# A change to a kernel

A Trainium2 kernel in raw Bass. Each change is traced through the code before it is run; then its result is given, and at the end why.

## The inputs

From the reference program:

~~~python
D_MODEL = 1024
BATCH = 1
SEQ = 512
DEPTH = 1
DEC_BATCH = 8
DEC_SEQ = 8
PAST_LEN = 2048
PAGE_SIZE = 128
SSM_WIDTH = D_MODEL // 2
SSM_GROUP = 16
SSM_GROUPS = SSM_WIDTH // SSM_GROUP
SSM_STATE = 64
DT_MIN = 0.001
DT_MAX = 0.1
SWA_HEADS = 8
SWA_KV_HEADS = 2
SWA_REP = SWA_HEADS // SWA_KV_HEADS
SWA_HEAD_DIM = 64
SWA_WIDTH = SWA_HEADS * SWA_HEAD_DIM
SWA_KV_WIDTH = SWA_KV_HEADS * SWA_HEAD_DIM
WINDOW = 128
REL_BUCKETS = 32
REL_MAX_DIST = 128
MEM_TOKENS = 256
MEM_HEADS = 4
MEM_HEAD_DIM = 128
MEM_WIDTH = MEM_HEADS * MEM_HEAD_DIM
N_BRANCHES = 3
IN_SPLITS = (SSM_WIDTH, SWA_WIDTH, SWA_KV_WIDTH, SWA_KV_WIDTH, MEM_WIDTH)
IN_COLS = sum(IN_SPLITS) + N_BRANCHES * D_MODEL
N_EXPERT_GROUPS = 4
EXPERTS_PER_GROUP = 8
N_EXPERTS = N_EXPERT_GROUPS * EXPERTS_PER_GROUP
TOP_K_IN_GROUP = 2
D_EXPERT = D_MODEL // 4
EPS = 1e-6
NEG_INF = -1e30
kernel_name = 'hybrid_s5_swa_sink_memx_hmoe_step'
~~~

The reference program's inputs, by name, type and shape:

~~~text
x_prompt: float32 [1, 512, 1024]
x_sample: float32 [8, 8, 1024]
cache_swa_k: float32 [1, 8, 128, 2, 64]
cache_swa_v: float32 [1, 8, 128, 2, 64]
state_ssm_re: float32 [1, 8, 32, 64]
state_ssm_im: float32 [1, 8, 32, 64]
cache_mem_k: float32 [1, 8, 256, 4, 128]
cache_mem_v: float32 [1, 8, 256, 4, 128]
mem_prompt: float32 [1, 256, 1024]
norm1_g: float32 [1, 1024]
w_in: float32 [1, 1024, 4864]
lam_re: float32 [1, 32, 64]
lam_im: float32 [1, 32, 64]
log_dt: float32 [1, 32]
bm_re: float32 [1, 32, 64, 16]
bm_im: float32 [1, 32, 64, 16]
cm_re: float32 [1, 32, 16, 64]
cm_im: float32 [1, 32, 16, 64]
d_skip: float32 [1, 512]
w_glu: float32 [1, 512, 512]
b_glu: float32 [1, 512]
sinks: float32 [1, 8]
rel_table: float32 [32, 8]
mem_norm_g: float32 [1, 1024]
w_mem_kv: float32 [1, 1024, 1024]
w_br_ssm: float32 [1, 512, 1024]
w_br_swa: float32 [1, 512, 1024]
w_br_mem: float32 [1, 512, 1024]
w_out: float32 [1, 1024, 1024]
norm2_g: float32 [1, 1024]
w_rg: float32 [1, 1024, 4]
b_rg: float32 [1, 4]
w_rexp: float32 [1, 1024, 32]
b_rexp: float32 [1, 32]
w_e_gate: float32 [1, 32, 1024, 256]
w_e_up: float32 [1, 32, 1024, 256]
w_e_down: float32 [1, 32, 256, 1024]
final_norm_g: float32 [1024]
~~~

## The kernel

This version passes the check below. Parts that the changes do not touch are left out, as marked.

~~~python
from contextlib import ExitStack
import concourse.bass as bass
from concourse import mybir
F32 = mybir.dt.float32
F32R = mybir.dt.float32r
U32 = mybir.dt.uint32
I32 = mybir.dt.int32
ALU = mybir.AluOpType
ACT = mybir.ActivationFunctionType
AX = mybir.AxisListType.X
P = 128
D = 1024
KT = D // P
NP_, NB, NQ = 512, 8, 8
T = NP_ + NB * NQ
TT = 5
ROWS = [128, 128, 128, 128, 64]
WROWS, WTOK = [64, 128, 128, 128, 128], [512, 0, 128, 256, 384]
TH = T // 2
G, CH, ST = 32, 16, 64
# ... lines 21 to 33 left out
WB = 2048
NBLOCKS = 35
RING = 4
# ... lines 37 to 42 left out
O_Z = 17408
O_O = 19712
# ... lines 45 to 50 left out
O_RS, O_EPS, O_KTS = 30784, 30800, 30816
# ... lines 52 to 54 left out
O_PW = 32608
O_A = 34336
O_XH = O_A + 18688
WORDS = O_XH + 6 * T + TH
DMA_SCRATCH = 2048
REGIONS = [(0, O_TH), (O_TH, O_H7), (O_H7, O_A), (O_A, O_XH), (O_XH, WORDS)]
# ... lines 61 to 65 left out
A_VT, A_Y, A_UC, A_TAIL = O_A, O_A + 4096, O_A + 8704, O_A + 12800
A_US = A_TAIL
A_KS = A_TAIL + 4096
A_S = A_TAIL
SLOTS = PC + NB + 1 + NB
A_ZERO = A_TAIL + 5184
A_UP = A_TAIL
A_XR = [O_A + 1024 * t for t in range(4)] + [O_A + 8704]
O_XG, O_DG = O_O, O_UG
A_MK, A_MV = O_A, O_A + 2048
A_MKV, A_KMT, A_SB, A_SKT = O_A + 4096, O_A + 6144, O_A + 7168, O_A + 7444
A_SC, A_PT, A_BI, A_SV, A_SVN = O_A + 8532, O_A + 10580, O_A + 12628, O_A + 14676, O_A + 15700
A_QZ, A_QS, A_SEL = O_A + 16724, O_A + 17748, O_A + 18004
A_THG = O_A + 8704
O_QM = O_O + 2304
A_WG = [O_W + 2048, O_W + 4096, O_A + 4096, O_A + 6144, O_A + 10240]
A_OSH, A_OMH = O_Z, O_A + 10240
def x_high(kt, half):
    if kt < 6 or (kt == 6 and half == 0):
        return O_XH + kt * T + half * TH
    return O_SM + (kt * 2 + half - 13) * TH
X_PARTS = [(O_XH + kt * T, kt * T, T) for kt in range(6)]
X_PARTS += [(O_XH + 6 * T, 6 * T, TH), (O_SM, 6 * T + TH, TH), (O_SM + TH, 7 * T, T)]
XS = [f"x{part}" for part in range(len(X_PARTS))]
EARLY_HI = {3: O_UG, 4: O_A, 5: O_A + 2048, 6: O_UG, 7: O_A + 10752, 8: O_Z + 256, 9: O_A + 8704, 10: O_A + 10752, 11: O_Z + 256, 12: O_O}
def raw_at(b):
    return {NBLOCKS - 2: O_A + 8192, NBLOCKS - 1: O_A + 12544}.get(b, O_W + (b % RING) * WB)
HI_AT = {("p", 0): A_SV, ("p", 1): O_A + 2048, ("g", 3): A_BI, ("g", 4): O_A, ("g", 5): O_UG,
         ("p", 2): O_A + 4096, ("g", 6): O_A, ("g", 7): O_A + 2048, ("p", 3): O_A + 6144,
         ("w", 0): O_A, ("w", 1): O_A + 2048, ("w", 2): O_A + 4096, ("w", 3): O_A + 6144}
SUM_AT = {1: (24320, 24832, 25344, 25856), 2: tuple(O_A + at for at in (16640, 17152, 17664, 18176)),
          3: (28928, 29440, 27648, 28160), 4: (29952, 30816, 26624, 27136)}
# ... lines 98 to 104 stand in the diff
    return SUM_AT[t][2 * (kt // 4) + high] + kt % 4 * 128
def sample_at(kt):
    return (26368, 28672)[kt // 4] + kt % 4 * NB * NQ
def of_sums(whats):
    return [part for w in whats for part in ([w + (k,) for k in range(3)] if isinstance(w, tuple) and w[0] == "m" else [w])]
HIGHS, LOWS = of_sums(HIGHS), of_sums(LOWS)
M_X2 = O_X
M_X2T = O_X + 2048
# ... lines 113 to 117 left out
M_JUNK = O_A + 14400
# ... lines 119 to 122 left out
SLOTS_E = [straight(a) for a in (raw_at(NBLOCKS - 6), O_XH, O_A + 14592, raw_at(NBLOCKS - 5), 22272, O_A + 10240, O_SM)]
SLOTS_E += [[(O_XH + 2048, ((1, 1536),), 0, 1536), (26368, ((2304, 2), (1, 256)), 1536, 512)]]
SLOTS_E += [straight(24320), straight(O_A + 16640), [(27648, ((1280, 2), (1, 1024)), 0, 2048)]]
SLOTS_E += [straight(a) for b in (0, 2) for a in (raw_at(NBLOCKS - 4 + b), raw_at(NBLOCKS - 3 + b), HI_AT["w", b], HI_AT["w", b + 1])]
# ... lines 127 to 160 left out
R_GX, R_GE, R_EP, R_EM, R_ED = _take(TT), _take(4 * TT), _take(32), _take(8 * TT), _take(TT)
R_EK, R_M, R_MC = _take(2 * TT), _take(32 * TT), _take(32 * TT)
R_MK = O_KT + 3 * NP_
R_TM = O_PW + 1024
R_SIDE = R_TM + 192
R_SEL = [O_X + 4096 + 128 * t for t in range(4)] + [R_SIDE]
# ... lines 167 to 171 left out
R_EV, R_TB = _take(256), _take(64)
# ... lines 173 to 184 left out
def plan_jobs():
    jobs = [f"u{t}" for t in range(TT - 1)] + ["rsb", "u4"] + [f"kv{t}" for t in range(TT)]
    jobs += ["q0", "kT"] + [f"q{m}" for m in range(1, 4)] + ["g00", "g01"] + [f"K{i}" for i in range(2)] + ["g02", "g03"]
    jobs += [f"VT{i}" for i in range(4)] + [f"U{i}" for i in range(4)] + [f"B{i}" for i in range(4)]
    jobs += [f"g0{d}" for d in range(4, 8)] + [f"qm{m}" for m in range(4)] + [f"Y{i}" for i in range(4)]
    jobs += [f"g{j}" for j in range(EARLY)]
    jobs += [f"Z{i}" for i in range(4)] + [f"mm{i}" for i in range(4)] + ["kmT"]
    jobs += [f"G{m}" for m in range(4)]
    n = len(UNITS)
# ... lines 194 to 202 stand in the diff
    for t in range(1, TT):
        if t == 1:
            jobs += ["w01", "w11", "x2T0", "w21", "lg0", "w31", "rk0"]
            continue
        jobs += [f"x2T{t - 1}", f"w0{t}", f"tb{t - 2}", f"lg{t - 1}", f"w2{t}", f"rk{t - 1}"]
    jobs += ["x2T4", "xs", "tb3", "lg4", "rk4", "xs2", "tb4", "cnt"]
# ... lines 209 to 214 stand in the diff
    PIECES += [f"p{_j}"] + ([f"g{_j + 3}a", f"g{_j + 3}b"] if _j + 3 < 16 else [])
FILL = [2, 1, 1, 1, 1, 1, 1, 1, 1, 1, 2, 1, 4, 4, 4, 4]
def pieces_at(step):
    first = sum(FILL[:step])
    return PIECES[first:first + FILL[step]] if step < len(FILL) else PIECES[first:]
def piece_block(piece):
    kind, n = piece[0], int(piece[1:].rstrip("ab"))
    return kind, n // (2 if kind == "g" else 4)
# ... lines 223 to 229 left out
def block_index(block):
    if block[0] == "w":
        return NBLOCKS - 4 + block[1]
    return NBLOCKS - 4 - len(BRANCH_BLOCKS) + BRANCH_BLOCKS.index(block)
# ... lines 234 to 238 left out
def loads_to(b):
    return sum(not is_high_only(n) for n in range(b % RING, b + 1, RING))
# ... lines 241 to 249 left out
def build(nc, small, ssm, h0, xT, x, memT, mem, wstream, wexp, bias, sbias, skT, sv, mkT, mv, cache_k, cache_v,
# ... lines 251 to 253 left out
    kvs_d = nc.dram_tensor("kv_sample", [64, 256], F32)
# ... lines 255 to 263 left out
    with ExitStack() as ctx:
# ... lines 265 to 273 left out
        def at(off, *dims, p0=0, pn=P):
            return view(sb, off, dims, p0, pn)
        def r32(off, n):
            return view(sr, off, ((1, n),))
        def pat(i, off, *dims, p0=0, pn=P):
            return bass.AP(ps[i], p0 * 1024 + off, [[1024, pn]] + [[s, n] for s, n in dims])
        ident = at(O_ID, (1, 128))
        ps_ready = sem("ps_ready")
        ps_free = [sem(f"ps_free{i}") for i in range(4)]
        vec_step, act_step = sem("vec_step"), sem("act_step")
        w_ready = [sem(f"w_ready{i}") for i in range(RING)]
        w_used = sem("w_used")
        ld = {n: sem("ld_" + n) for n in ("small", "ssm", "const", "h0", "memT", "mem", "bias", "samp", "svn", "uc", "T",
# ... lines 287 to 298 left out
        yc_sb, gelu_in, gelu_th, zc_ready, z_sb = sem("yc_sb"), sem("gelu_in"), sem("gelu_th"), sem("zc_ready"), sem("z_sb")
        qm_sb, memn, mkv_sb, kmT_sb, thg_sb, zz_ready = (sem(n) for n in (
# ... lines 301 to 310 left out
        hi_ready, lo_ready, sel0_ready = sem("hi_ready"), sem("lo_ready"), sem("sel0_ready")
# ... lines 312 to 328 left out
        def pair(job):
            return J[job] % 4
        def filled(eng, job):
            eng.wait_ge(ps_ready, J[job] + 1)
# ... lines 333 to 344 left out
        class Chain:
            def __init__(self, eng, step):
                self.eng, self.step, self.count, self.last = eng, step, {}, None
            def do(self, ins, to=None, value=None):
                to = self.step if to is None else to
                ins.then_inc(to, 1)
                self.count[id(to)] = self.count.get(id(to), 0) + 1
                self.last = (to, self.count[id(to)] if value is None else value)
            def free(self, ins, job):
                self.do(ins, ps_free[pair(job)], free_count(job))
            def settle(self):
                self.eng.wait_ge(*self.last)
        @block.sync
        def _(sp):
# ... lines 359 to 364 left out
            first_block(3).then_inc(w_ready[0], 16)
            sp.dma_start(at(O_W + WB, (1, WB)), wstream[1]).then_inc(w_ready[1], 16)
# ... lines 367 to 370 left out
            sp.dma_start(at(O_W + 2 * WB, (1, WB)), wstream[2]).then_inc(w_ready[2], 16)
            sp.dma_start(at(O_TH, (1, 2048)), ssm).then_inc(ld["ssm"], 16)
            sp.dma_start(at(O_W + 3 * WB, (1, WB)), wstream[3]).then_inc(w_ready[3], 16)
            data = RING
            for b in range(RING, NBLOCKS - 2):
                if not is_high_only(b):
                    sp.wait_ge(w_used, b + 1 - RING)
                    sp.dma_start(at(O_W + b % RING * WB, (1, WB)), wstream[data]).then_inc(w_ready[b % RING], 16)
                    data += 1
            for b in (NBLOCKS - 2, NBLOCKS - 1):
                sp.wait_ge(w_ready[b % RING], 16 * (loads_to(b) - 1))
                filled(sp, f"O{len(UNITS) - 1}" if b == NBLOCKS - 2 else last_piece(("g", 7)))
                sp.dma_start(at(raw_at(b), (1, WB)), wstream[data + b - (NBLOCKS - 2)]).then_inc(w_ready[b % RING], 16)
# ... lines 384 to 423 left out
            def load_gain():
                sp.dma_start(at(M_GF, (1, D)), bass.AP(rows.tensor, rows.offset + D, [[0, P], [1, D]])).then_inc(ld["gf"], 16)
# ... lines 426 to 457 left out
        def _(pe):
            blocks_taken = [0]
            def take(job):
                if J[job] >= 4:
                    pe.wait_ge(ps_free[pair(job)], J[job] // 4)
            def weights():
                b = blocks_taken[0]
                blocks_taken[0] += 1
                if not is_high_only(b):
                    pe.wait_ge(w_ready[b % RING], 16 * loads_to(b))
                return raw_at(b)
            owed = []
            def signed(ins):
                if owed:
                    ins.then_inc(*owed.pop(0))
# ... lines 473 to 475 left out
            def three(out, w_hi, w_lo, x_hi, x_lo, start, stop, n=TH, steps=None):
                hi, lo = ((n, 1), (n, 1)) if steps is None else ((s, 2) for s in steps)
                x_hi, x_lo = view(sr, x_hi, (hi, (1, n))), view(sr, x_lo, (lo, (1, n)))
                mm(out, r32(w_hi, 128), x_hi, start=start, stop=False)
                mm(out, r32(w_hi, 128), x_lo, start=False, stop=False)
                return mm(out, r32(w_lo, 128), x_hi, start=False, stop=stop)
            def turn_tile(*a):
                return signed(nc.tensor.transpose(*a))
            def columns(job, w, wstep, src, kts):
                take(job)
                p = pair(job)
                for half in range(2):
                    for kt in range(kts):
                        last = mm(pat(p, half * 512, (1, TH)), at(w + kt * wstep, (1, 128)),
                                  at(src + kt * T + half * TH, (1, TH)), start=(kt == 0), stop=(kt == kts - 1))
                return last
# ... lines 492 to 498 left out
            def split_block(jobs, between=None):
                b = blocks_taken[0]
                w = weights()
                pe.wait_ge(lo_ready, LOWS.index(b) + 1)
                for i, job in enumerate(jobs):
                    split_columns(job, EARLY_HI[b] + i * 128, w + i * 128).then_inc(ps_ready, 1)
# ... lines 505 to 538 left out
            for t in range(4):
                rows_of(f"u{t}", 256, wu[1], 256, 256, O_XG, t).then_inc(ps_ready, 1)
# ... lines 541 to 546 left out
            last.then_inc(ps_ready, 1)
            take("u4")
            side_by_side("u4", sample_x, [(wu[0], 256), (wu[1], 256)]).then_inc(ps_ready, 1)
            owed.append((w_used, 2))
            w = weights()
            for t in range(TT - 1):
                take(f"kv{t}")
                rows_of(f"kv{t}", 0, w, 256, 256, O_XG, t).then_inc(ps_ready, 1)
            take("kv4")
            side_by_side("kv4", sample_x, [(w, 128), (w + 128, 128)]).then_inc(ps_ready, 1)
            owed.append((w_used, 1))
            pe.wait_ge(ld["const"], 16)
            def turn_keys():
# ... lines 560 to 564 left out
                last.then_inc(ps_ready, 1)
            pe.wait_ge(lo_ready, LOWS.index(XS[-1]) + 1)
# ... lines 567 to 570 left out
            for i in range(2):
# ... lines 572 to 577 left out
                last.then_inc(ps_ready, 1)
            split_block(["g02", "g03"])
            pe.wait_ge(ssm_built, 2)
            for i in range(4):
# ... lines 582 to 585 left out
                last.then_inc(ps_ready, 1)
            for i in range(4):
# ... lines 588 to 593 left out
                last.then_inc(ps_ready, 1)
            for i in range(4):
# ... lines 596 to 602 left out
                last.then_inc(ps_ready, 1)
# ... lines 604 to 607 left out
            pe.wait_ge(ld["T"], 16 * L)
            pe.wait_ge(scanned, 1)
            for i in range(4):
# ... lines 611 to 616 left out
                last.then_inc(ps_ready, 1)
            for j in range(0, EARLY, 2):
                split_block([f"g{j}", f"g{j + 1}"])
            for i in range(4):
                pe.wait_ge(zc_ready, i + 1)
                take(f"Z{i}")
# ... lines 623 to 625 left out
                last.then_inc(ps_ready, 1)
            for i in range(4):
                w = weights()
                take(f"mm{i}")
                pe.wait_ge(lo_ready, LOWS.index(f"mm{i}") + 1)
                for t in range(2):
                    for kt in range(KT):
                        mo = kt * MEM + t * 128
                        last = three(pat(pair(f"mm{i}"), t * 512, (1, 256)), A_MKH + mo, A_MK + mo, A_MMH[i] + kt * 256, w + kt * 256,
                                     kt == 0, kt == KT - 1, 256)
                last.then_inc(ps_ready, 1)
                owed.append((w_used, 1))
            pe.wait_ge(mkv_sb, 2)
            take("kmT")
            for h in range(MH):
                for t in range(2):
# ... lines 642 to 651 stand in the diff
                take(f"S{n}")
                p = pair(f"S{n}")
                if kind == "w":
                    k0, kn = (a - 1, 256) if a else (0, 128)
                    for pair_ in range(2):
                        for side in range(2):
                            keys = O_KT if side == b else O_KTS
                            last = mm(pat(p, side * 512 + pair_ * 256, (1, kn)),
# ... lines 660 to 665 left out
                elif kind == "ws":
                    pe.wait_ge(ld["samp"], 48)
                    pe.wait_ge(qz_ready, 2)
                    for bb in range(NB):
# ... lines 670 to 681 left out
                last.then_inc(ps_ready, 1)
            def turn(n):
# ... lines 684 to 701 left out
                last.then_inc(ps_ready, 1)
            def outputs(n):
# ... lines 704 to 720 left out
                elif kind == "ws":
                    pe.wait_ge(ld["svn"], 32)
# ... lines 723 to 740 left out
                last.then_inc(ps_ready, 1)
            def rotate(n):
                pe.wait_ge(sel_ready, SAMPLE.index(n) + 1)
# ... lines 744 to 746 left out
                last.then_inc(ps_ready, 1)
# ... lines 748 to 755 left out
            def piece(name):
                kind, n, blk = name[0], int(name[1:].rstrip("ab")), piece_block(name)
                if blk not in held:
                    held[blk] = weights()
                    if ("h", blk[1]) in BRANCH_BLOCKS and kind == "g":
                        held["h", blk[1]] = weights()
                w = held[blk]
                if kind != "c":
                    pe.wait_ge(lo_ready, LOWS.index(blk) + 1)
                    wh = high_at(blk)
                if kind == "g":
                    half = "ab".index(name[-1])
                    take(name)
                    for kt in range(KT):
                        wo, xo = (n % 2) * 128 + kt * 256, kt * T + half * TH
                        last = three(pat(pair(name), 0, (1, TH)), wh + wo, w + wo, x_high(kt, half), O_X + xo, kt == 0, kt == KT - 1)
                elif kind == "c":
                    if name == "c0":
                        pe.wait_ge(zz_ready, 1)
                    last = columns(name, w + (n % 4) * 512, 128, O_Z, 4)
                else:
                    if name == "p0":
                        pe.wait_ge(lo_ready, LOWS.index("os") + 1)
                    if name == "p8":
                        pe.wait_ge(lo_ready, LOWS.index("om") + 1)
                    take(name)
                    for half in range(2):
                        for kt in range(4):
                            wo, xo = (n % 4) * 512 + kt * 128, kt * T + half * TH
                            last = three(pat(pair(name), half * 512, (1, TH)), wh + wo, w + wo,
                                         (A_OSH if n < 8 else A_OMH) + xo, O_O + n // 8 * 2304 + xo, kt == 0, kt == 3)
                last.then_inc(ps_ready, 1)
                pieces_left.pop(0)
                done = 0
                for b in list(held):
                    if any(piece_block(q) == owner(b) for q in pieces_left):
                        break
                    del held[b]
                    done += 1
                if done:
                    owed.append((w_used, done))
            scores(0)
            for n in range(n_units + 1):
                here = pieces_at(n)
# ... lines 800 to 805 stand in the diff
                if n - 2 in SAMPLE:
                    rotate(n - 2)
                for q in here:
                    piece(q)
                if n < n_units:
                    turn(n)
            for q in pieces_at(n_units + 1):
                piece(q)
            def turn_norm(t):
                R = WROWS[t]
                pe.wait_ge(h_ready, 4 * (t + 1))
                take(f"x2T{t}")
# ... lines 818 to 820 left out
                last.then_inc(ps_ready, 1)
            def logits(t):
# ... lines 823 to 830 left out
                last.then_inc(ps_ready, 1)
            def ranks(t):
# ... lines 833 to 839 left out
                last.then_inc(ps_ready, 1)
            def table(t):
# ... lines 842 to 850 left out
                last.then_inc(ps_ready, 1)
            w_out = [None] * 4
            for b in (0, 2):
                w_out[b], w_out[b + 1] = weights(), weights()
                take(f"w{b}0")
                side_by_side(f"w{b}0", sample_at, [(w_out[b], 256), (w_out[b + 1], 256)]).then_inc(ps_ready, 1)
            for b in range(4):
                job = f"w{b}1"
                take(job)
                pe.wait_ge(lo_ready, LOWS.index(("w", b)) + 1)
# ... lines 861 to 863 left out
                last.then_inc(ps_ready, 1)
# ... lines 865 to 869 left out
            for t in range(2, TT):
                for b in (0, 2):
# ... lines 872 to 879 left out
                    last.then_inc(ps_ready, 1)
# ... lines 881 to 886 left out
            def first_rows(t):
# ... lines 888 to 897 left out
                if t in (0, 3):
                    last.then_inc(ps_ready, 1)
# ... lines 900 to 910 left out
            mm(pat(pair("cnt"), 0, (1, 32)), at(O_ONE, (1, 128)), at(R_MC + (TT - 1) * 32, (1, 32)),
               start=True, stop=True).then_inc(ps_ready, 1)
# ... lines 913 to 1018 left out
            def picked_on_seed(t):
                pe.wait_ge(seeded, list(SEEDED).index(t) + 1)
# ... lines 1021 to 1063 left out
        def _(act):
            c = Chain(act, act_step)
            fn = nc.scalar.activation
            act.dma_start(at(O_SM + S_IN, (1, N_SMALL)), small).then_inc(ld["small"], 16)
# ... lines 1068 to 1071 left out
            act.dma_start(at(O_ID, (1, 128)), const[:, 0:128]).then_inc(ld["const"], 16)
            act.wait_ge(ld["small"], 16)
# ... lines 1074 to 1084 left out
            fn(at(O_RS, (1, TT)), at(O_RS, (1, TT)), ACT.Sqrt, scale=1.0 / D, bias=at(O_EPS, (1, 1))).then_inc(root_ready, 1)
# ... lines 1086 to 1090 left out
            def copy_sides(job, dst, n, to):
                filled(act, job)
                for i in range(2):
                    ins = fn(at(dst + i * n, (1, n), pn=64), pat(pair(job), 0, (1, n), p0=64 * i, pn=64), ACT.Copy,
                             scale=at(O_RS + 4, (1, 1), p0=64 * i, pn=64))
# ... lines 1096 to 1100 left out
            def high_x(part):
                dst, src, n = X_PARTS[part]
                fn(r32(dst, n), at(O_X + src, (1, n)), ACT.Copy).then_inc(hi_ready, 1)
            def early_high(b):
                act.wait_ge(w_ready[b % RING], 16 * loads_to(b))
                fn(r32(EARLY_HI[b], WB), at(raw_at(b), (1, WB)), ACT.Copy).then_inc(hi_ready, 1)
            act.wait_ge(rs_ready, 1)
            for t in range(TT - 1):
                R = ROWS[t]
                copy_out(f"u{t}", at(A_US + t * 512, (1, 512), pn=R), pat(pair(f"u{t}"), 0, (1, 512), pn=R), u_sb,
                         scale=at(O_RS + t, (1, 1), pn=R))
# ... lines 1112 to 1116 left out
            for part in range(7):
                act.wait_ge(xn_ready, part + 1)
                high_x(part)
            for t in range(TT - 1):
                R = ROWS[t]
                copy_out(f"kv{t}", at(O_KV + t * 256, (1, 256), pn=R), pat(pair(f"kv{t}"), 0, (1, 256), pn=R), kv_sb,
                         scale=at(O_RS + t, (1, 1), pn=R))
                if t == 0:
                    act.wait_ge(lo_ready, 1)
# ... lines 1126 to 1176 left out
            for i in range(4):
# ... lines 1178 to 1180 left out
                fn(at(A_GL + (i % 2) * 1024, (1, 1024), pn=NC), at(A_GL + (i % 2) * 1024, (1, 1024), pn=NC), ACT.Tanh,
                   scale=0.7978845608028654).then_inc(gelu_th, 1)
            def high_weights(block):
                b = block_index(block)
                act.wait_ge(w_ready[b % RING], 16 * loads_to(b))
                if block == ("g", 2):
                    act.wait_ge(w_used, b + 2 - RING)
                fn(r32(high_at(block), 2048), at(raw_at(b), (1, WB)), ACT.Copy).then_inc(hi_ready, 1)
            def high_memory(i):
                b = MEM_BLOCK + i
                act.wait_ge(w_ready[b % RING], 16 * loads_to(b))
                fn(r32(A_MMH[i], WB), at(raw_at(b), (1, WB)), ACT.Copy).then_inc(hi_ready, 1)
            early_gate(1)
            act.wait_ge(memn, 1)
            fn(r32(A_MKH, 2048), at(A_MK, (1, 2048)), ACT.Copy).then_inc(hi_ready, 1)
# ... lines 1196 to 1200 left out
            for i in range(4):
                filled(act, f"Z{i}")
                for half in range(2):
                    ins = fn(at(O_Z + i * T + half * 4, (1, 4), (L, NC)), pat(pair(f"Z{i}"), half * 512, (NC, 4), (1, NC)),
                             ACT.Copy, scale=0.5)
                    if half:
                        c.free(ins, f"Z{i}")
# ... lines 1208 to 1210 left out
                act.sem_inc(z_sb, 1)
# ... lines 1212 to 1214 left out
            filled(act, "mm0")
            high_memory(2)
            act.wait_ge(ld["mem"], 16)
            for t in range(2):
                act.wait_ge(squares, TT + t)
                fn(at(A_MKV, (1, D)), at(A_MV + t * D, (1, D)), ACT.Square, accum_out=at(O_RS + 8 + t, (1, 1))).then_inc(squares, 1)
            act.wait_ge(squares, TT + 2)
            fn(at(O_RS + 8, (1, 2)), at(O_RS + 8, (1, 2)), ACT.Sqrt, scale=1.0 / D, bias=at(O_EPS, (1, 1))).then_inc(root_ready, 1)
            act.wait_ge(rs_ready, 2)
            for i in range(4):
                filled(act, f"mm{i}")
                c.do(fn(at(A_MKV + i * 256, (1, 256)), pat(pair(f"mm{i}"), 0, (1, 256)), ACT.Copy, scale=at(O_RS + 8, (1, 1))))
                copy_out(f"mm{i}", at(A_MKV + 1024 + i * 256, (1, 256)), pat(pair(f"mm{i}"), 512, (1, 256)), mkv_sb,
# ... lines 1228 to 1233 stand in the diff
            for m in range(4):
                filled(act, f"G{m}")
                c.free(fn(at(A_THG + m * T, (TH, 2), (1, TH)), pat(pair(f"G{m}"), 0, (512, 2), (1, TH)), ACT.Tanh, scale=0.5,
                          bias=at(O_SM + S_BG + m, (1, 1))), f"G{m}")
            act.wait_ge(*c.last)
            act.sem_inc(thg_sb, 1)
            def stat(n, k):
                return O_SM + S_ST + (n % 2) * 28 + 4 * k
            def exponentials(n):
                kind, a, b = UNITS[n]
                act.wait_ge(stat_ready, n + 1)
                sc = A_SC + (n % 2) * 1024
                if n >= 2:
                    filled(act, f"T{n - 2}")
# ... lines 1248 to 1253 left out
                else:
                    for m in range(4 if kind == "m" else 1):
                        ins = fn(at(sc + m * 256, (1, 256)), pat(pair(f"S{n}"), m * 256, (1, 256)), ACT.Exp, scale=MEM_SCALE,
# ... lines 1257 to 1259 left out
                    c.free(ins, f"S{n}")
# ... lines 1261 to 1311 left out
            def high(dst, src, n):
                fn(r32(dst, n), at(src, (1, n)), ACT.Copy).then_inc(hi_ready, 1)
            def high_sum(d):
                act.wait_ge(gate_used, 9 + d)
                for tiles in SUM_PARTS:
# ... lines 1317 to 1322 left out
                    ins.then_inc(hi_ready, 1)
# ... lines 1324 to 1391 left out
            for t in range(TT):
# ... lines 1393 to 1406 left out
                fn(ss, ss, ACT.Sqrt, scale=1.0 / D, bias=at(O_EPS, (1, 1), pn=R)).then_inc(rt_ready, 1)
# ... lines 1408 to 1410 left out
            fn(last, last, ACT.Copy, scale=at(R_SS + 4, (1, 1), pn=WROWS[4])).then_inc(x2_ready, 1)
# ... lines 1412 to 1414 left out
            def rows_turned(i):
                act.wait_ge(xt_ps, i + 1)
                wait_pos(act, gu_ps, i)
                fn(at(M_XGT, (1, 1024)), pat(0, 0, (1, 1024)), ACT.Copy).then_inc(xT_sb, 1)
            def hidden_turned(i):
                act.wait_ge(hT_ps, i + 1)
                wait_pos(act, y_ps, i)
                fn(at(M_HT, (1, 256)), pat(2, 0, (1, 256)), ACT.Copy).then_inc(hT_sb, 1)
# ... lines 1423 to 1440 left out
            for half in range(2):
                act.wait_ge(*((y_ps, NPAIR) if half else (y_half, 1)))
                fn(r32(L_HI + half * 512, 512), pat(3, half * 512, (1, 512)), ACT.Copy, scale=at(L_W, (1, 1))).then_inc(y_hi, 1)
# ... lines 1444 to 1446 left out
            for n, t in enumerate(ORDER):
                R = WROWS[t]
                ss = at(R_SS + 8 + t, (1, 1), pn=R)
                act.wait_ge(*((y_sum, 1) if t == 2 else (more_ps, SUMMED.index(t) + 1)))
# ... lines 1451 to 1453 left out
                fn(ss, ss, ACT.Sqrt, scale=1.0 / D, bias=at(O_EPS, (1, 1), pn=R)).then_inc(rootf, 1)
        @block.vector
        def _(dve):
# ... lines 1457 to 1469 left out
            dve.wait_ge(ld["small"], 16)
# ... lines 1471 to 1489 left out
            dve.wait_ge(ld["const"], 16)
# ... lines 1491 to 1533 left out
            for kt in range(KT):
                ins = v.tensor_tensor(at(O_X + kt * T, (1, T)), at(O_XG + kt * T, (1, T)), pat(pair("rsb"), 0, (1, T)), ALU.mult)
# ... lines 1536 to 1540 left out
            def low_x(part):
                hi, src, n = X_PARTS[part]
                dve.wait_ge(hi_ready, HIGHS.index(f"x{part}") + 1)
                v.tensor_tensor(r32(O_X + src, n), at(O_X + src, (1, n)), r32(hi, n).bitcast(F32), ALU.subtract).then_inc(lo_ready, 1)
            def early_low(b):
                dve.wait_ge(hi_ready, HIGHS.index(b) + 1)
                v.tensor_tensor(r32(raw_at(b), WB), at(raw_at(b), (1, WB)), r32(EARLY_HI[b], WB).bitcast(F32),
                                ALU.subtract).then_inc(lo_ready, 1)
            dve.wait_ge(ld["ssm"], 16)
# ... lines 1550 to 1568 left out
            for hf in range(2):
# ... lines 1570 to 1578 left out
                ins = v.tensor_tensor(at(A_Y + g0 * 144, (1, 2304)), at(A_Y + g0 * 144, (1, 2304)), at(tmp, (1, 2304)), ALU.add)
# ... lines 1580 to 1585 left out
            for hf in range(2):
# ... lines 1587 to 1594 left out
                ins = v.tensor_tensor(at(O_O + g0 * 128, (1, 2048)), at(O_O + g0 * 128, (1, 2048)), at(tmp, (1, 2048)), ALU.add)
# ... lines 1596 to 1600 left out
            dve.wait_ge(ld["const"], 16)
# ... lines 1602 to 1605 left out
            dve.wait_ge(ld["uc"], 16)
# ... lines 1607 to 1645 left out
            CS = SLOTS * G
# ... lines 1647 to 1660 left out
            def inside(j):
                before, here = ((A_S + n * G, (CS, 2), (8 * G, 8), (1, G)) for n in (j - 1, j))
# ... lines 1663 to 1672 left out
            def carry(k, n):
# ... lines 1674 to 1679 left out
                here = at(A_S + 8 * k * G, (8 * G, n), (G, 7), (1, G))
# ... lines 1681 to 1691 left out
            dve.wait_ge(ld["h0"], 16)
# ... lines 1693 to 1706 left out
            def gelu_end(i):
# ... lines 1708 to 1710 left out
                c.settle()
# ... lines 1712 to 1718 left out
            dve.wait_ge(ld["memT"], 16)
            c.do(v.tensor_tensor(at(A_MK, (MEM, KT), (1, MEM)), at(A_MK, (MEM, KT), (1, MEM)),
                                 at(O_SM + S_GM, (1, KT), (0, MEM)), ALU.mult), memn)
            def low_memory(what, src, hi):
                dve.wait_ge(hi_ready, HIGHS.index(what) + 1)
                v.tensor_tensor(r32(src, 2048), at(src, (1, 2048)), r32(hi, 2048).bitcast(F32), ALU.subtract).then_inc(lo_ready, 1)
            low_memory("mk", A_MK, A_MKH)
            for i in range(3):
                low_memory(f"mm{i}", raw_at(MEM_BLOCK + i), A_MMH[i])
# ... lines 1728 to 1733 stand in the diff
            dve.wait_ge(cleared, 16)
            op(v.memset(at(A_QZ, (1, 1024)), 0.0), False)
            dve.wait_ge(q_sb, 4)
            dve.wait_ge(qm_sb, 4)
            c.settle()
            for kv in range(2):
                for side in range(2):
                    op(v.tensor_copy(at(A_QS + 8 * side, (32, NB), (16, 2), (1, NQ), p0=64 * kv, pn=64),
                                     at(O_Q + 2 * kv * T + 512, (NQ, NB), (T, 2), (1, NQ), p0=64 * side, pn=64)), False)
# ... lines 1743 to 1752 stand in the diff
                kind, a, b = UNITS[n]
                filled(dve, f"S{n}")
                if n >= 2:
                    filled(dve, f"T{n - 2}")
                p, sc = pair(f"S{n}"), A_SC + (n % 2) * 1024
                if kind in ("w", "ws"):
                    if kind == "w":
                        keys, k0 = (256, 0) if a else (128, 128)
# ... lines 1761 to 1763 left out
                        if n == 0:
                            dve.wait_ge(ld["bias"], 16)
                        c.free(v.scalar_tensor_tensor(sc_v, ps_v, SWA_SCALE, bias_v, ALU.mult, ALU.add), f"S{n}")
                    else:
# ... lines 1768 to 1770 left out
                        for kv in range(2):
                            ins = v.scalar_tensor_tensor(at(sc + kv * 512, (256, 2), (1, keys)),
# ... lines 1773 to 1787 left out
            def divide(n):
                kind, a, b = UNITS[n]
                if kind in ("w", "ws"):
                    dve.wait_ge(exp_ready, SWA.index(n) + 1)
# ... lines 1792 to 1823 left out
            def piece(name):
                kind, n = name[0], int(name[1:])
                filled(dve, name)
                d = n % 8
                m0 = at(O_TH + d * T, (1, T))
                gate = O_TH + d * T if kind == "c" else gate_slot(n)
                if kind == "p":
                    dve.wait_ge(gate_sb, n + 1)
                g2 = at(gate, (TH, 2), (1, TH))
                c.free(v.scalar_tensor_tensor(g2, g2, 1.0, pat(pair(name), 0, (512, 2), (1, TH)), ALU.add, ALU.mult), name)
                if kind == "p":
                    c.settle()
                    if n < 8:
                        c.do(v.scalar_tensor_tensor(m0, m0, 0.5, at(gate, (1, T)), ALU.mult, ALU.add), gate_used)
                    else:
                        c.do(v.tensor_tensor(at(O_TH + d * T, (1, NP_)), at(O_TH + d * T, (1, NP_)), at(gate, (1, NP_)), ALU.add))
                        c.do(v.tensor_tensor(at(sample_at(d), (1, NB * NQ)), at(O_TH + d * T + NP_, (1, NB * NQ)),
                                             at(gate + NP_, (1, NB * NQ)), ALU.add), gate_used)
            def low(what, src, hi, n):
                k = HIGHS.index(what) + 1
                dve.wait_ge(hi_ready, k)
                v.tensor_tensor(r32(src, n), at(src, (1, n)), r32(hi, n).bitcast(F32), ALU.subtract).then_inc(lo_ready, 1)
            def low_weights(block):
                low(block, raw_at(block_index(block)), high_at(block), WB)
            def low_sum(d):
                for k, tiles in enumerate(SUM_PARTS):
                    src = O_TH + d * T + WTOK[tiles[0]]
                    dve.wait_ge(hi_ready, HIGHS.index(("m", d, k)) + 1)
                    if len(tiles) == 1:
                        lo, x, hi = r32(sum_at(tiles[0], d, 0), 128), at(src, (1, 128)), r32(sum_at(tiles[0], d, 1), 128)
                    else:
                        (lo, hi), x = ([sum_at(t, d, h) for t in tiles] for h in (0, 1)), at(src, (128, 2), (1, 128))
                        lo, hi = (view(sr, a, ((b - a, 2), (1, 128))) for a, b in (lo, hi))
                    v.tensor_tensor(lo, x, hi.bitcast(F32), ALU.subtract).then_inc(lo_ready, 1)
            n_units = len(UNITS)
            maxima(0)
            for n in range(n_units + 2):
                if n + 1 < n_units:
# ... lines 1862 to 1867 stand in the diff
                    low("os", O_O, A_OSH, 2304)
                if n == 10:
                    low_weights(("p", 0))
                if n == 15:
                    low("om", O_O + 2304, A_OMH, 2304)
                    low_weights(("p", 2))
                for q in pieces_at(n):
                    if q[0] != "g":
                        piece(q)
# ... lines 1877 to 1933 left out
            def choose(t):
                R, lg, gm, ix = WROWS[t], R_LG + 40 * t, R_GM + 8 * t, R_IX + 8 * t
                em, gx, mk = R_EM + 8 * t, R_GX + t, R_MK + 32 * t
# ... lines 1937 to 1958 left out
                if t:
                    ins = v.tensor_tensor(mc, at(R_MC + 32 * (t - 1), (1, 32)), at(R_M + 32 * t, (1, 32)), ALU.add)
# ... lines 1961 to 1963 left out
            def place_rows(t):
                R, mk = WROWS[t], R_MK + 32 * t
# ... lines 1966 to 1972 left out
            def select_first(t):
                R, mk, sel, tmp = WROWS[t], R_MK + 32 * t, R_SEL[t], R_SIDE + 128
# ... lines 1975 to 1993 left out
            def add_table(t):
                filled(dve, f"tb{t}")
                tb, part = at(R_TB, (1, 32)), pat(pair(f"tb{t}"), 0, (1, 32))
# ... lines 1997 to 2013 left out
            dve.wait_ge(ld["wr"], 16)
            c.do(v.tensor_tensor(at(M_WR, (40, KT), (1, 40)), at(M_WR, (40, KT), (1, 40)), at(M_GT, (1, KT), (0, 40)),
                                 ALU.mult), wr_ready)
            dve.wait_ge(ld["rows"], 32)
# ... lines 2018 to 2131 left out
            def seed(t):
                R = WROWS[t]
                dve.wait_ge(opened, list(SEEDED).index(t) + 1)
                c.do(v.scalar_tensor_tensor(pat(PICKED[t], 0, (1, D), pn=R), at(A_WG[t] + D, (1, D), pn=R),
                                            at(R_W1 + t, (1, 1), pn=R), at(A_WG[t], (1, D), pn=R), ALU.mult, ALU.add), seeded)
            def low_rows(half):
                dve.wait_ge(y_hi, half + 1)
                v.scalar_tensor_tensor(r32(L_LO + half * 512, 512), pat(3, half * 512, (1, 512)), at(L_W, (1, 1)),
                                       r32(L_HI + half * 512, 512).bitcast(F32), ALU.mult, ALU.subtract).then_inc(y_lo, 1)
# ... lines 2141 to 2147 left out
            with dve.If(overflow(dve) > 0):
# ... lines 2149 to 2169 left out
                for dst, n in ((L_HI, 1024), (L_LO, 1024), (L_SEL, 640)):
                    v.memset(r32(dst, n).bitcast(F32), 0.0).then_inc(y_lo, 1)
                dve.wait_ge(ld["gf"], 32)
# ... lines 2173 to 2177 left out
            def combine(t):
                R = WROWS[t]
                rows_in(dve, t)
                dve.wait_ge(more_ps, SUMMED.index(t) + 1)
                c.do(v.scalar_tensor_tensor(at(H_AT[t], (1, D), pn=R), at(A_WG[t] + D, (1, D), pn=R), at(R_W1 + t, (1, 1), pn=R),
                                            pat(PICKED[t], 0, (1, D), pn=R), ALU.mult, ALU.add), y_sum)
            def finish(t):
# ... lines 2185 to 2187 left out
                dve.wait_ge(rootf, ORDER.index(t) + 1)
                if t == ORDER[0]:
                    dve.wait_ge(ld["gf"], 16)
# ... lines 2191 to 2203 left out
        def _(pool):
# ... lines 2205 to 2216 left out
            pool.dma_start(at(A_UC, (1, 4096), pn=NC), u_d[:, :].rearrange("(c j) f -> c (j f)", j=L)).then_inc(ld["uc"], 16)
            pool.wait_ge(kv_sb, TT)
            pool.dma_start(kvs_d[:, :], at(O_KV + 4 * 256, (1, 256), pn=64)).then_inc(kvs_out, 16)
# ... lines 2220 to 2227 left out
            pool.dma_start(at(A_S + 64 * G, (SLOTS * G, 2), (1, NB * G)), h0).then_inc(ld["h0"], 16)
            filled(pool, "B3")
            for s in range(L):
                pool.dma_start(at(A_VT, (128, G), (1, 128), p0=CH * s, pn=CH),
                               k_d[:, :, 112 - CH * s:240 - CH * s].rearrange("g h c -> h g c")).then_inc(ld["T"], 16)
# ... lines 2233 to 2235 left out
            filled(pool, "Y3")
            pool.dma_start(at(A_MK, (1, KT * MEM)), memT).then_inc(ld["memT"], 16)
            pool.dma_start(at(A_MV, (D, 2), (1, D)), mem.rearrange("(t p) d -> p t d", p=P)).then_inc(ld["mem"], 16)
            pool.wait_ge(kvs_out, 16)
            pool.dma_start(at(A_SKT, (136, NB), (1, 128)), skT[:, :, :]).then_inc(ld["samp"], 16)
            pool.dma_start(at(A_SB, (1, 276)), sbias).then_inc(ld["samp"], 16)
            pool.wait_ge(kT_sb, 1)
            pool.dma_start(at(A_SKT + 128, (136, NB), (1, NQ)), at(O_KT + 512, (NQ, NB), (1, NQ))).then_inc(ld["samp"], 16)
            pool.wait_ge(zc_ready, 4)
            filled(pool, "mm3")
            pool.dma_start(at(A_BI, (1, 2048)), bias).then_inc(ld["bias"], 16)
            pool.dma_start(at(A_SV, (1, 1024)), sv).then_inc(ld["svn"], 16)
            pool.wait_ge(ld["svn"], 16)
            pool.dma_start(at(A_SVN, (128, NB), (1, 128), pn=NQ),
                           kvs_d[:, 128:256].rearrange("(b q) f -> q b f", q=NQ)).then_inc(ld["svn"], 16)
            store(out_sk[:, 0:120, :], cache_k[:, 8:128, :])
            store(out_sv[:, 0:120, :], cache_v[:, 8:128, :])
            store(out_sk[:, 120:128, :], kvs_d[:, 0:128].rearrange("(b q) f -> b q f", q=NQ))
            store(out_sv[:, 120:128, :], kvs_d[:, 128:256].rearrange("(b q) f -> b q f", q=NQ))
            pool.wait_ge(mkv_sb, 4)
# ... lines 2256 to 2262 stand in the diff
            for t in range(TT):
                R = WROWS[t]
                if t == TT - 2:
                    pool.wait_ge(lo_ready, LOWS.index(("m", 4, 2)) + 1)
                    pool.dma_start(at(M_WR, (1, 368)), wr).then_inc(ld["wr"], 16)
                    pool.dma_start(at(M_G2, (1, D)), bass.AP(rows.tensor, rows.offset, [[0, P], [1, D]])).then_inc(ld["rows"], 16)
                    pool.dma_start(at(R_TRI, (1, N_CONST - 128)), const[:, 128:N_CONST]).then_inc(ld["rows"], 16)
                filled(pool, "p7" if t < TT - 2 else "p15")
                if t == TT - 1:
                    pool.wait_ge(lo_ready, LOWS.index(("m", 7, 2)) + 1)
                pool.dma_start(at(H_AT[t], (1, D), pn=R), x[WTOK[t]:WTOK[t] + R, :])\
                    .then_inc(ld_kv[t] if t < TT - 1 else ld_x4, 16)
            for t in range(TT):
                R = WROWS[t]
                if t == TT - 1:
                    pool.wait_ge(h_ready, 4 * TT)
                    pool.wait_ge(ld["rows"], 32)
# ... lines 2280 to 2313 left out
            with pool.If(overflow(pool) > 0):
# ... lines 2315 to 2318 left out
                pool.wait_ge(ld["gf"], 16)
# ... lines 2320 to 2327 left out
def kernel(**inputs):
# ... lines 2329 to 2351 left out
    at = np.cumsum([0, 512, 512, 256, 512])
# ... lines 2353 to 2387 left out
    sv = cv.transpose(1, 0, 2).reshape(P, -1)
# ... lines 2389 to 2398 left out
    ins = dict(small=small, ssm=ssm, h0=h0, xT=xT, x=x, memT=memT, mem=a["mem_prompt"][0], wstream=wstream, wexp=wexp, bias=bias, sbias=sbias,
               skT=skT, sv=sv, mkT=mkT, mv=mv, cache_k=ck, cache_v=cv, const=const.astype(f32), rows=rows, wr=wr)
# ... lines 2401 to 2419 left out
~~~

## The check

Each version is built for the chip and then run in the instruction-level simulator with its race detector on. The run must end, and the outputs must be finite and agree with the reference within bounds. A version can fail by a data race, a semaphore race, a deadlock, NaN or inf, wrong values, a read of memory that it has not written, or a refusal by the build. The simulator fills memory that was never written with NaN and refuses most reads of bytes that still belong to an earlier tile. The race detector takes semaphore waits and drains, with what follows from them, as order. Queue order serves between TensorE's matmuls and transposes, except in the row-tile case below; on another engine it does not order a compute instruction's write after an earlier compute instruction's read, whatever the distance. It also counts as data races, when nothing orders them, two engines on one PSUM bank and 32-partition quadrant, reads included; two matmuls from different row tiles of one tiling mode into one bank and quadrant; and two Pool instructions in which different Q7 cores both read or both write the same 16 partitions, the cores being counted from each operand's start partition. A wait on an engine's compute instruction covers its earlier compute instructions. Most reads of SBUF or PSUM bytes last written under another tensor's name are refused, padding included.

## Change 1, to the kernel above

~~~diff
--- before.py
+++ after.py
@@ -98,7 +98,13 @@
 SUM_PARTS = ((1,), (2,), (3, 4))
 A_MKH, A_MMH = O_A + 14848, [A_TAIL, O_A + 10752, A_TAIL, O_A + 8704]
 MEM_BLOCK = 13
-HIGHS = XS + [3, 4, 5, 6, 7, 8, 9, 10, 11, 12, "mk", "mm0", "mm1", "mm2", "mm3", ("g", 2), ("g", 3), ("p", 0), "os", ("p", 1), ("g", 4), ("g", 5), "om", ("p", 2), ("g", 6), ("m", 0), ("g", 7),
+GLU_BLOCK = MEM_BLOCK + 4
+A_GLUH = O_O
+def z_high(kt):
+    return A_MV + kt * T if kt < 3 else O_PW + T
+def z_low(kt):
+    return A_MMH[1] + kt * T if kt < 3 else O_PW + 2 * T
+HIGHS = XS + [3, 4, 5, 6, 7, 8, 9, 10, 11, 12, "mk", "mm0", "mm1", "mm2", "mm3", "za", "zb", "glu", ("g", 2), ("g", 3), ("p", 0), "os", ("p", 1), ("g", 4), ("g", 5), "om", ("p", 2), ("g", 6), ("m", 0), ("g", 7),
          ("m", 1), ("p", 3), ("m", 2), ("m", 3), ("w", 0), ("m", 4), ("w", 1), ("m", 5), ("m", 6), ("m", 7), ("w", 2), ("w", 3)]
 LOWS = [what for what in HIGHS if not (isinstance(what, tuple) and what[0] == "w")] + [("w", b) for b in range(4)]
 def sum_at(t, kt, high):
@@ -194,9 +200,10 @@
     jobs += ["S0"]
     for i in range(n + 1):
         jobs += [f"S{i + 1}"] if i + 1 < n else pieces_at(i)[:1]
+        jobs += pieces_at(i) if i in AHEAD else []
         jobs += [f"O{i - 1}"] if i >= 1 else []
         jobs += [f"R{i - 2}"] if i >= 2 and UNITS[i - 2][0] in ("ws", "ms") else []
-        jobs += pieces_at(i) if i + 1 < n else pieces_at(i)[1:]
+        jobs += [] if i in AHEAD else pieces_at(i) if i + 1 < n else pieces_at(i)[1:]
         jobs += [f"T{i}"] if i < n else []
     jobs += pieces_at(n + 1)
     jobs += ["w00", "w20"]
@@ -209,6 +216,7 @@
     return {j: i for i, j in enumerate(jobs)}
 EARLY = 4
 WARM = 4
+AHEAD = (1, 2)
 PIECES = [f"g{j}{h}" for j in range(EARLY, EARLY + 2) for h in "ab"] + [f"c{d}" for d in range(8)] + ["g6a", "g6b"]
 PIECES += [f"p{j}" for j in range(EARLY + 3)] + [f"g{j}{h}" for j in range(EARLY + 3, EARLY + 6) for h in "ab"]
 for _j in range(EARLY + 3, 16):
@@ -642,10 +650,16 @@
                     last = turn_tile(pat(pair("kmT"), h * 256 + t * 128, (1, 128)),
                                                at(A_MKV + t * 1024 + h * 128, (1, 128)), ident)
             last.then_inc(ps_ready, 1)
-            pe.wait_ge(z_sb, 4)
             w = weights()
+            pe.wait_ge(lo_ready, LOWS.index("glu") + 1)
             for m in range(4):
-                columns(f"G{m}", w + m * 128, 512, O_Z, 4).then_inc(ps_ready, 1)
+                take(f"G{m}")
+                for half in range(2):
+                    for kt in range(4):
+                        wo = kt * 512 + m * 128
+                        last = three(pat(pair(f"G{m}"), half * 512, (1, TH)), A_GLUH + wo, w + wo, z_high(kt) + half * TH,
+                                     z_low(kt) + half * TH, kt == 0, kt == 3)
+                last.then_inc(ps_ready, 1)
             owed.append((w_used, 1))
             def scores(n):
                 kind, a, b = UNITS[n]
@@ -800,6 +814,8 @@
                 if n + 1 < n_units:
                     scores(n + 1)
                 else:
+                    piece(here.pop(0))
+                while n in AHEAD and here:
                     piece(here.pop(0))
                 if n >= 1:
                     outputs(n - 1)
@@ -1228,6 +1244,12 @@
                          scale=at(O_RS + 9, (1, 1)))
                 if i == 0:
                     high_memory(3)
+                if i == 1:
+                    fn(r32(z_high(0), 3 * T), at(O_Z, (1, 3 * T)), ACT.Copy).then_inc(hi_ready, 1)
+                if i == 2:
+                    fn(r32(z_high(3), T), at(O_Z + 3 * T, (1, T)), ACT.Copy).then_inc(hi_ready, 1)
+                    act.wait_ge(w_ready[GLU_BLOCK % RING], 16 * loads_to(GLU_BLOCK))
+                    fn(r32(A_GLUH, WB), at(raw_at(GLU_BLOCK), (1, WB)), ACT.Copy).then_inc(hi_ready, 1)
             high_weights(("g", 2))
             copy_out("kmT", at(A_KMT, (1, 1024)), pat(pair("kmT"), 0, (1, 1024)), kmT_sb)
             act.wait_ge(par_ready, 1)
@@ -1728,6 +1750,12 @@
             dve.wait_ge(root_ready, 2)
             c.do(v.reciprocal(at(O_RS + 8, (1, 2)), at(O_RS + 8, (1, 2))), rs_ready)
             low_memory("mm3", raw_at(MEM_BLOCK + 3), A_MMH[3])
+            filled(dve, "mm1")
+            for what, kt, n in (("za", 0, 3 * T), ("zb", 3, T)):
+                dve.wait_ge(hi_ready, HIGHS.index(what) + 1)
+                v.tensor_tensor(r32(z_low(kt), n), at(O_Z + kt * T, (1, n)), r32(z_high(kt), n).bitcast(F32),
+                                ALU.subtract).then_inc(lo_ready, 1)
+            low_memory("glu", raw_at(GLU_BLOCK), A_GLUH)
             low_memory(("g", 2), raw_at(block_index(("g", 2))), high_at(("g", 2)))
             dve.wait_ge(z_sb, 4)
             filled(dve, "mm3")
@@ -1743,10 +1771,11 @@
             c.settle()
             dve.sem_inc(qz_ready, 1)
             c.do(v.tensor_copy(at(A_QZ, (128, NB), (40, 4), (1, NQ)), at(O_QM + 512, (NQ, NB), (T, 4), (1, NQ))), qz_ready)
-            dve.wait_ge(thg_sb, 1)
-            ins = v.scalar_tensor_tensor(at(O_Z, (1, 4 * T)), at(A_THG, (1, 4 * T)), 1.0, at(O_Z, (1, 4 * T)), ALU.add, ALU.mult)
-            c.do(ins, zz_ready)
-            c.settle()
+            def gated():
+                dve.wait_ge(thg_sb, 1)
+                ins = v.scalar_tensor_tensor(at(O_Z, (1, 4 * T)), at(A_THG, (1, 4 * T)), 1.0, at(O_Z, (1, 4 * T)), ALU.add, ALU.mult)
+                c.do(ins, zz_ready)
+                c.settle()
             def stat(n, k, m=4):
                 return at(O_SM + S_ST + (n % 2) * 28 + 4 * k, (1, m))
             def maxima(n):
@@ -1862,6 +1891,8 @@
                     maxima(n + 1)
                 if n < n_units:
                     divide(n)
+                if n == 0:
+                    gated()
                 if n - 1 in SAMPLE:
                     select(n - 1)
                 if n == 11:
@@ -2256,7 +2287,9 @@
             store(out_mem.rearrange("(t p) f -> p t f", p=128), at(A_MKV, (1024, 2), (1, 1024)))
             for a in range(2):
                 for part, src in enumerate((mkT, mv)):
-                    if part or a:
+                    if not part and not a:
+                        filled(pool, "G3")
+                    else:
                         filled(pool, f"{'S' if part else 'O'}{UNITS.index(('ms', a if part else a - 1, 0))}")
                     for b4 in range(4):
                         pool.dma_start(at(A_MK + b4 * 1024, (1, 1024)), src[4 * a + b4]).then_inc(ld_kv[b4], 16)
~~~

### Trace

1. Hunks in order.
 - Constants: `GLU_BLOCK` = 17, `A_GLUH = O_O`, `z_high`, `z_low`; `HIGHS` gains "za", "zb", "glu" between "mm3" and ("g", 2).
 - `plan_jobs` and `AHEAD = (1, 2)`: the pieces of steps 1 and 2 come before the `O` job. The PE step loop does likewise.
 - PE `G` jobs: split into `three(...)` with a wait on `lo_ready` instead of `z_sb`.
 - ACT: three high copies inside the mm loop.
 - DVE: `filled(dve, "mm1")`, two z lows and the glu low.
 - DVE: the product of `A_THG` and `O_Z` becomes `gated()`, called at n == 0 after `divide(0)`.
 - Pool: the first `mkT` load into `A_MK` now waits for G3.

2. Are the two counters still matched? ACT issues mm3 at i == 0, za at i == 1, zb and glu at i == 2, then `high_weights(("g", 2))`. DVE issues mm3, za, zb, glu, g2. Both match the list, and LOWS keeps the same order, so PE's wait for "glu" covers za and zb too. Closed.

3. Sizes: T = 576. z_high(0..2) is O_A+2048..3776. z_high(3) is 32608+576 = 33184..33760. z_low(3) is 33760..34336, ending exactly at O_A = 34336. z_low(0..2) is O_A+10752..12480. A_GLUH is 19712..21760, below O_QM = 22016. No view crosses the O_A region boundary.

4. Does z_high overwrite `A_MV` while it is still read? The `Square` instructions read it, and `act.wait_ge(squares, TT + 2)` precedes the loop, so those reads have finished. Does z_low overwrite a live mm1 high? `filled(dve, "mm1")` orders it after the PE reads. Does A_GLUH land on EARLY_HI[12]? ACT has waited for mm2 by then, and PE runs the early gates before the Z jobs. All three close. Whether O_PW has another reader is in left-out lines.

5. Who writes O_Z before the high copy? ACT's Z loop does, ending in `act.sem_inc(z_sb, 1)`; its settling lines are left out. DVE's read of O_Z follows the hi_ready increment of a later ACT instruction, which covers the earlier ones.

6. Block 17 needs w_used >= 14, that is, block 13 (mm0) consumed. Its increment rides on the next signed PE instruction, before mm2 is filled, so ACT's wait at i == 2 can be met. PE's mm3 needs only the mm3 high, issued at i == 0. No cycle appears here.

7. Pool load: `A_MK + b4 * 1024` covers O_A..O_A+4096 and so z_high(0..2). `filled(pool, "G3")` follows all G reads. Closed.

8. Job order: at n = 1 the plan gives S2, g5a, O0, T1; PE does scores(2), the while loop over `here`, outputs(0), then turn(1). At n = 2 it is S3, g5b, O1, R0 if sampled, T2. They agree. The first "c" piece is at step 3, after zz_ready from n == 0. ACT's own order for these pieces is left out.

9. `A_THG` is O_A+8704 to O_A+11008. Slots: m=0 8704..9280, m=1 9280..9856, m=2 9856..10432, m=3 10432..11008. Does m=3 hit z_low, from 10752? It does, but ACT writes it only after `filled(act, "G3")`, when every G matmul has read z_low. Closed.

10. Now the moved `gated()`. Before, `dve.wait_ge(thg_sb, 1)`, the read of A_THG and a settle stood before `maxima(0)`. What else lives there? `A_SC` is O_A+8532, and `sc = A_SC + (n % 2) * 1024`: unit 0 is 8532..9556, unit 1 is 9556..10580. Both lie over A_THG.

11. DVE's order now: `maxima(0)`, then in trip n = 0 `maxima(1)`, `divide(0)`, `gated()`. So `maxima(0)` writes scores over the m=0 slot, and `maxima(1)` writes over parts of slots 1 to 3, before DVE reads the tanh values. Unit 0 is a window unit, since the bias wait sits in that branch, and its write goes to `sc_v`. The exact `sc_v` pattern is left out, but it is built from `sc`, and four heads of 128 or 256 keys pass offset 172, where A_THG begins.

12. Is DVE's score write at least ordered with ACT's tanh writes? `maxima(1)` waits for `filled(dve, "S1")`. PE's `take("S1")` waits for the release of the job four places earlier. The order is G0, G1, G2, G3, S0, S1, so that job is G1. Nothing there requires the tanh of G2 or G3 to have finished. ACT writes O_A+9856..10432 for G2 while DVE may write 9556..10580 for S1. The only wait on `thg_sb` is now inside `gated()`, later on DVE. The two writers have no order over the same bytes.

13. Does a wait elsewhere supply it? The `exp_ready` wait in `divide(0)` comes after `maxima(1)`. `filled(S0)` carries only G0's release. The `bias` wait is a Pool DMA behind mm3. None covers G2's tanh.

14. A second pair: `maxima(1)` allows the stat that releases ACT's `exponentials(1)`, which works at sc = O_A+9556, while `gated()` on DVE still reads A_THG there. For n = 1 the ACT side waits on `stat_ready` 2, not on `zz_ready`. That is a read on DVE against a write on ACT with nothing between them. Beyond the races, the gate would multiply by scores or exponentials instead of tanh, giving wrong values on any schedule.

15. Ranking: the unordered accesses to A_THG/A_SC are met in the simulator during the attention start, well before any output comparison. The overwritten gate values would also make outputs wrong, but only at the final comparison. The forecast is a data race on O_A+9556..10580, first between ACT's gate tanh and DVE's score writes.

Verdict before the run: it fails with a data race (chance of passing: 4 in 100).

### Result

The version failed with a data race.

~~~text
RaceCondition: Single-core race (core 0)
WRITE(sb3) without proper synchronization with prior op WRITE(sb3) which is Activation instruction #117, but this WRITE is only synchronized with Activation instructions through #116.
Prior Instruction I-6802 : ACT Activation wait:S[ps_ready]>=61 out=[dt.float32@sb3_set+9280:[[18688, 128], [1, 576]]] in=[dt.float32@ps0_set:[[1024, 128], [512, 2], [1, 288]], dt.float32@sb2_set+15729:[[17504, 128], [1, 1]], 0.5, 0] func=ActivationFunctionType.Tanh  update:S[ps_free0]++1
Current Instruction I-8033 : DVE TensorScalarPtr wait:S[ld_bias]>=16 out=[dt.float32@sb3_set+8532:[[18688, 128], [256, 4], [1, 128]]] in=[dt.float32@ps3_set:[[1024, 128], [256, 4], [1, 128]], 0.125, dt.float32@sb3_set+12756:[[18688, 128], [256, 4], [1, 128]]] op0=AluOpType.mult reverse0=False op1=AluOpType.add reverse1=False apply_transpose=False is_tensor_scalar_addr=False is_scalar_tensor_tensor=True is_tensor_tensor_scan=False negate_second_output=False  update:S[ps_free3]++1
~~~

## Trying a fix

Steps 11 to 13 found the overlap, but it bites one unit earlier: the S0 write in maxima(0) starts at 8532, and its fourth head, 9300 to 9428, meets G1's tanh at 9280 (#117). PS3's release covers only G0's (#116). The deferred gated() call is at fault.

~~~diff
--- before.py
+++ after.py
@@ -1886,4 +1886,5 @@
                     v.tensor_tensor(lo, x, hi.bitcast(F32), ALU.subtract).then_inc(lo_ready, 1)
             n_units = len(UNITS)
+            gated()
             maxima(0)
             for n in range(n_units + 2):
@@ -1892,6 +1893,4 @@
                 if n < n_units:
                     divide(n)
-                if n == 0:
-                    gated()
                 if n - 1 in SAMPLE:
                     select(n - 1)
~~~

With gated() ahead of maxima(0), the thg_sb wait orders all four gate tanhs before any score write, and the settle ends the reads of A_THG before A_SC reuses it. ACT reaches thg_sb without needing a score, so no cycle appears. The split gate matmuls and the AHEAD order stay. What remains is a fault hidden behind this one, likely in the reordered pieces or another user of O_PW in left-out lines. Chance of passing: 84 in 100.

The patched version passed the check.

The run confirms that ordering `gated()` ahead of `maxima(0)` closes the race and that the feared second fault did not show; the patched version was not run on a chip. This is a cure, without added order beyond what the shared bytes require. It gives up the change's deferral of the gate product past the first scores. Keeping that would need `A_THG` at bytes clear of `A_SC` and `A_PT`, whose liveness rests on left-out lines.

## Why change 1 failed

The deciding rule is the check's demand for semaphore order between engines. The Trainium skill's architecture overview calls unsynced concurrent access to the same memory a real hazard. Before the change, the `thg_sb` wait, the product and its settle stood before `maxima(0)`. A chip would be harmed: `maxima(0)` always follows G0's tanh and overwrites 8788..8916 before `gated()` reads it.

The trace in hindsight. The forecast of a data race between ACT's gate tanh and DVE's score writes was right. Steps 10, 11 and 13 decide it: the moved wait, the overlap and the missing order. Step 15 is false in placing the first race "on O_A+9556..10580": the pair met first is `maxima(0)` against G1's tanh. Step 11 saw `maxima(0)` reach only the m=0 slot, and step 12 tested only `maxima(1)` against G2 and G3. Step 13 held the missing fact, "`filled(S0)` carries only G0's release", but did not apply it to G1. Step 6 is false in saying that PE's mm3 needs only the mm3 high: PE waits on `lo_ready` for "mm3", so it needs DVE's low too, which DVE issues before its `filled(dve, "mm1")`; the step's conclusion stands. Step 14's race with `exponentials(1)` rests partly on left-out lines and was not reached by the failing run. Its wrong gate values follow from the printed code. The patched version has neither, since `gated()` reads and settles before any score is written or any `exponentials` is allowed.

To carry over. When a consumer and its wait are moved later, check every buffer sharing its bytes, whichever engine writes it. Unless it is ordered before the producers, no such write may come before the consumer's read, even one that is ordered after the producers. For each such writer, trace which of the producers' instructions its remaining waits really cover.
